# A change to a kernel

A Trainium2 kernel in raw Bass. Each change is traced through the code before it is run; then its result is given, and at the end why.

## The inputs

From the reference program:

~~~python
D_MODEL = 1024
BATCH = 1
SEQ = 256
DEPTH = 1
SSM_EXPAND = 2
SSM_D_INNER = SSM_EXPAND * D_MODEL
SSM_HEAD_DIM = 64
SSM_HEADS = SSM_D_INNER // SSM_HEAD_DIM
SSM_GROUPS = 4
SSM_STATE = 128
SSM_CONV = 4
SSM_CHUNK = 128
SSM_CONV_DIM = SSM_D_INNER + 2 * SSM_GROUPS * SSM_STATE
ATT_HEADS = 16
ATT_HEAD_DIM = 64
ATT_WIDTH = ATT_HEADS * ATT_HEAD_DIM
IDX_HEADS = 8
IDX_HEAD_DIM = 64
TOPK_MAX = 256
Q_BLOCK = 128
NEG_INF = -1e30
MEM_LEN = 256
X_HEADS = 4
X_HEAD_DIM = D_MODEL // X_HEADS
MOE_GROUPS = 4
MOE_EXPERTS_PER_GROUP = 8
MOE_EXPERTS = MOE_GROUPS * MOE_EXPERTS_PER_GROUP
MOE_TOPK = 2
MOE_HIDDEN = 512
EPS = 1e-6
IN_SPLIT_SIZES = (SSM_D_INNER, SSM_CONV_DIM, SSM_HEADS,
                  ATT_WIDTH, ATT_HEAD_DIM, ATT_HEAD_DIM,
                  IDX_HEADS * IDX_HEAD_DIM, IDX_HEAD_DIM, IDX_HEADS,
                  D_MODEL, D_MODEL)
D_IN_PROJ = sum(IN_SPLIT_SIZES)
kernel_name = "hybrid_ssd_dsa_hmoe_block"
~~~

The reference program's inputs, by name, type and shape:

~~~text
x: float32 [1, 256, 1024]
mem: float32 [1, 256, 1024]
norm_mix: float32 [1, 1024]
w_in: float32 [1, 1024, 8936]
conv_w: float32 [1, 3072, 4]
conv_b: float32 [1, 3072]
dt_bias: float32 [1, 32]
a_log: float32 [1, 32]
d_skip: float32 [1, 32]
ssm_norm: float32 [1, 2048]
w_ssm_out: float32 [1, 2048, 1024]
w_att_out: float32 [1, 1024, 1024]
w_mix_out: float32 [1, 1024, 1024]
norm_x: float32 [1, 1024]
norm_mem: float32 [1, 1024]
w_xq: float32 [1, 1024, 1024]
w_xkv: float32 [1, 1024, 2048]
w_xo: float32 [1, 1024, 1024]
norm_moe: float32 [1, 1024]
w_rg: float32 [1, 1024, 4]
b_rg: float32 [1, 4]
w_re: float32 [1, 1024, 32]
b_re: float32 [1, 32]
w_e_gate: float32 [1, 32, 1024, 512]
w_e_up: float32 [1, 32, 1024, 512]
w_e_down: float32 [1, 32, 512, 1024]
norm_final: float32 [1024]
~~~

## The kernel

This version passes the check below. Parts that the changes do not touch are left out, as marked.

~~~python
import concourse.bass as bass
from concourse import mybir
from contextlib import ExitStack
F32 = mybir.dt.float32
F32R = mybir.dt.float32r
I32 = mybir.dt.int32
ACT = mybir.ActivationFunctionType
ALU = mybir.AluOpType
AXX = mybir.AxisListType.X
P = 128
SEQ, D = 256, 1024
NT = SEQ // P
KT = D // P
EPS = 1e-6
D_INNER, N_STATE, N_GROUPS, SSM_HEADS, HEAD = 2048, 128, 4, 32, 64
CONV_K = 4
ATT_HEADS, IDX_HEADS, TOPK = 16, 8, 64
X_HEADS = 4
EXPERTS, GROUPS, PER_GROUP, HID = 32, 4, 8, 512
CAP = 64
PAIRS = EXPERTS // 2
MAX_PASSES = SEQ // CAP
NEG = -1e30
TAKEN = -3e38
# ... lines 25 to 31 stand in the diff
SM_V, SM_WI, SM_DT, TM_W = 0, 64, 72, 104
def hybrid_block(nc, x, mem, norm_mix, w_in, conv_w, conv_b, dt_bias, a_log, d_skip, ssm_norm,
                 w_ssm_out, w_att_out, w_mix_out, norm_x, norm_mem, w_xq, w_xkv, w_xo, norm_moe,
                 w_rg, b_rg, w_re, b_re, w_e_gate, w_e_up, w_e_down, norm_final, out):
    ctx = ExitStack()
    with ctx:
        def sb(name, shape, dt=F32):
            return ctx.enter_context(nc.sbuf_tensor(name, shape, dt))
        def sem(name):
            return ctx.enter_context(nc.semaphore(name))
        ctx.enter_context(nc.allow_non_contiguous_dma(reason="a few small parameter vectors"))
        KB = 1024
        sizes = (("raw", 40), ("hi", 24), ("zs", 16), ("gates", 16), ("xdt", 16), ("ys", 16), ("bc", 8), ("q", 8),
# ... lines 45 to 62 left out
        bc = place("bc", [P, 8, SEQ], "bc")
        a_hi = place("a_hi", [P, 8, SEQ], "bc", F32R)
        qT = place("qT", [P, 8, SEQ], "q")
        a_lo = place("a_lo", [P, 8, SEQ], "q", F32R)
        xres = place("xres", [P, NT, D], "x")
        u_lo = place("u_lo", [P, KT, SEQ], "x", F32R)
        u_hi = place("u_hi", [P, KT, SEQ], "u", F32R)
# ... lines 70 to 84 left out
        xn_lo = place("xn_lo", [P, NT, KT, P], "misc", F32R, skip=8 * KB)
        comb_all = place("comb_all", [P, NT, MAX_PASSES * EXPERTS], "misc", skip=16 * KB)
        small_tm = sb("small_tm", [P, NT, TM_W])
        work = place("work", [P, 12, 384], "work")
        m_lo = place("m_lo", [P, KT, SEQ], "work", F32R, skip=6 * KB)
# ... lines 90 to 93 left out
        prm = sb("prm", [P, 448])
        wr = sb("wr", [P, KT, 36])
        st = sb("st", [P, 480])
        flat_xdt = xdt[:, :, :].rearrange("p a b -> p (a b)")
        flat_ys = ysT[:, :, :].rearrange("p a b -> p (a b)")
        flat_work = work[:, :, :].rearrange("p a b -> p (a b)")
# ... lines 100 to 103 left out
        kxT = flat_xdt[:, 0:2048].rearrange("p (k t) -> p k t", k=KT)
        vx = memn
        xn1 = flat_ys[:, 2048:4096].rearrange("p (i d) -> p i d", i=NT)
        qxT = flat_ys[:, 0:2048].rearrange("p (k t) -> p k t", k=KT)
        xn2 = xn1
        tT = qxT
        cacc = flat_work[:, 0:1024].rearrange("p (n w) -> p n w", n=4)
        rel = flat_work[:, 1536:1536 + 1536].rearrange("p (n w) -> p n w", n=2)
        prob = work[:, 0:4, :]
        probT = work[:, 4:6, :]
        albi = flat_qi[:, 0:768].rearrange("p (h w) -> p h w", h=2)
        seg = work[:, 0:4, :]
        mdec = work[:, 4:8, :]
# ... lines 117 to 129 stand in the diff
        brt = prm[:, 248:284]
        rev4 = prm[:, 284:288]
        rev32 = prm[:, 288:320]
        dt = prm[:, 320:384].rearrange("p (i h) -> p i h", i=NT)
        dA = prm[:, 384:448].rearrange("p (i h) -> p i h", i=NT)
# ... lines 135 to 142 left out
        xg = place("xg", [P, KT, 4 * CAP], "ys", skip=8 * KB)
# ... lines 144 to 149 left out
        S = place("S", [P, NT, 4, CAP], "work", F32R)
        ST = [place(f"ST{o}", [P, NT, P], "work", F32R, skip=(2 + o) * KB) for o in range(2)]
        gain_f = flat_work[:, 1024:2048]
        junk = place("junk", [P, 4, 512], "misc")
        rt = flat_work[:, 3072:4096]
        bank = [ctx.enter_context(nc.psum_tensor(f"bank{i}", [P, 512], F32)) for i in range(8)]
        acc_bank = [[bank[0], bank[1]], [bank[6], bank[7]]]
        landed = [sem(f"landed{s}") for s in range(RING)]
        moe_landed = [[sem(f"moe_landed{s}_{h}") for h in range(2)] for s in range(MOE_SLOTS)]
# ... lines 159 to 167 stand in the diff
        gainf_in = sem("gainf_in")
        consts = sem("consts")
        pool_chain = sem("pool_chain")
# ... lines 171 to 175 left out
        xn_ready = sem("xn_ready")
        tr_ready = sem("tr_ready")
        tr_evac = sem("tr_evac")
# ... lines 179 to 212 left out
        xn_hi_done, xn_lo_done = sem("xn_hi_done"), sem("xn_lo_done")
        gate_used, up_used, down_used = sem("gate_used"), sem("up_used"), sem("down_used")
        residual_in = sem("residual_in")
# ... lines 216 to 222 stand in the diff
                 + [f"vx{c}{i}" for c in range(2) for i in range(NT)] + [f"qx{b}" for b in range(8)]
                 + [f"xo{c}{i}" for c in range(2) for i in range(NT)])
        STEP = {s: n for n, s in enumerate(steps)}
        by_dve = [s[:2] in ("ao", "so", "mo", "xo") for s in steps]
        by_conv = [s[:2] in ("bc", "xs") for s in steps]
        by_act = [not d and not c for d, c in zip(by_dve, by_conv)]
        CONV_0 = STEP["bc0"]
        bank_no = [(n - CONV_0) % 4 if by_conv[n] else n % 2 for n in range(len(steps))]
        def wait_evac(eng, name_or_n):
            n = STEP[name_or_n] if isinstance(name_or_n, str) else name_or_n
# ... lines 233 to 236 left out
            else:
                eng.wait_ge(evac_act, sum(by_act[:n + 1]))
        def cols(w, c0, n):
# ... lines 240 to 246 stand in the diff
                               ("vx", w_xkv, D, 2), ("qx", w_xq, 0, 4), ("xo", w_xo, 0, 2)):
            for j in range(n):
                if kind == "ao":
                    units.append((f"ao{j}", w[0, :, 256 * j:256 * j + 256].rearrange("(t p) n -> p t n", p=P), 8))
                elif kind == "so":
                    units.append((f"so{j}", w[0, :, P * j:P * j + P].rearrange("(t p) n -> p t n", p=P), 16))
                elif kind in ("vx", "mo", "xo"):
                    for half in range(2):
                        src = cols(w, c0 + 512 * j, 512)[:, 4 * half:4 * half + 4, :] if kind == "vx" \
                            else rows(w, half, 512 * j)
                        units.append((f"{kind}{j}{half}", src, 4))
                        LAST_STEP[f"{kind}{j}{half}"] = f"{kind}{j}{half}"
                else:
                    units.append((f"{kind}{j}", cols(w, c0 + 256 * j, 256), KT))
                if kind == "so":
                    LAST_STEP[f"so{j}"] = f"so{j}"
# ... lines 263 to 270 stand in the diff
            n = UN[name]
            return [w[:, 0:unit_len(n)].rearrange("p (t n) -> p t n", t=units[n][2])
                    for w in (hi_w[:, n % HI_RING, :], lo_w[:, n % RING, :])]
        FIRST_STEP = {f"{k}{2 * j}": f"{k}{j}" for k in ("qi", "bc", "xs", "q", "z", "g", "ao", "kx", "qx")
                      for j in range(8) if f"{k}{j}" in UN}
        FIRST_STEP.update({"k": "kk", "tm0": "tm"})
        FIRST_STEP.update({f"so{j}": f"so{j}" for j in range(8)})
        FIRST_STEP.update({f"{k}{j}{h}": f"{k}{j}{h}" for k in ("vx", "mo", "xo") for j in range(2) for h in range(2)})
        def landed_value(n):
            return 16 * (n // RING + 1) + (16 * (len(PIECES[n % RING]) - 1) if n % RING < len(PIECES) else 0)
        def wait_low(eng, n):
            eng.wait_ge(lo_done, n + 1)
        def wait_used(eng, n):
            eng.wait_ge(proj_ready, STEP[LAST_STEP[units[n][0]]] + 1)
        block = ctx.enter_context(nc.Block())
        @block.sync
        def _(sp):
            def load_half(s, e, w, h):
                t = HID * D // P // w.shape[3]
                src = w[0:1, bass.ds(e, 1), :, :].rearrange("o e (p t) n -> p (o e t) n", p=P)
                sp.dma_start(moe_slot[s][h][:, :].rearrange("p (t n) -> p t n", t=t // 2),
                             src[:, t // 2 * h:t // 2 * h + t // 2, :])\
# ... lines 293 to 296 left out
            small_dmas = [(prow[0:24, :], conv_b[0, :].rearrange("(b p) -> b p", p=P)),
                          (prow[24:40, :], ssm_norm[0, :].rearrange("(b p) -> b p", p=P)),
                          (cwrow, conv_w[0, :, :].rearrange("(b q) k -> b (q k)", q=P)),
# ... lines 300 to 307 stand in the diff
                          (wr[:, :, 0:4], w_rg[0, :, :].rearrange("(p t) n -> p t n", t=KT)),
                          (wr[:, :, 4:36], w_re[0, :, :].rearrange("(p t) n -> p t n", t=KT))]
# ... lines 310 to 316 stand in the diff
                dst = raw_w[:, n % RING, 0:unit_len(n)].rearrange("p (t n) -> p t n", t=k)
                if n < len(PIECES):
                    for d0, s0, w in PIECES[n]:
                        sp.dma_start(dst[:, :, d0:d0 + w], cols(w_in, s0, w)).then_inc(landed[n], 16)
                else:
                    sp.dma_start(dst, src).then_inc(landed[n % RING], 16)
                if n == 2:
                    for dst, src in small_dmas:
                        sp.dma_start(dst, src).then_inc(prm_in, 16)
                if name == "ao3":
# ... lines 327 to 336 stand in the diff
            def load_two(kind, pair, w, used, turns):
                for h in range(2):
                    sp.wait_ge(used, 2 * turns - 1 + h)
# ... lines 340 to 346 left out
            def rest_of_pass(first):
                with sp.Fori(0, PAIRS // 2 - 2) as j:
# ... lines 349 to 358 left out
            def load_over_ring(s, h, e, w, raw_slot=None, hi_slot=None):
                wait_used(sp, max(n for n in range(len(units)) if raw_slot == n % RING or hi_slot == n % HI_RING))
                load_half(s, e, w, h)
            load_over_ring(UP + 1, 0, 1, w_e_up, raw_slot=3)
            sp.wait_ge(xo_ready, 2 * X_HEADS)
# ... lines 364 to 370 left out
            sp.wait_ge(residual_in, 1)
            load_expert(GATE[1] + 1, 3, w_e_gate)
            rest_of_pass(0)
            sp.wait_ge(route_ready, 1)
# ... lines 375 to 382 left out
            for i in range(NT):
                sp.wait_ge(f_out, i + 1)
                sp.dma_start(out[0, P * i:P * i + P, :], outb[:, i, :]).then_inc(stored, 16)
            sp.wait_ge(stored, 16 * NT)
        @block.gpsimd
        def _(pool):
# ... lines 389 to 396 left out
            nc.gpsimd.memset(st[:, 470:474], 0.0).then_inc(ident_ready, 1)
# ... lines 398 to 407 left out
            nc.gpsimd.memset(st[:, 475:476], 0.0).then_inc(consts, 1)
# ... lines 409 to 466 left out
            gate_y(SSM_HEADS // 2 - 1)
        @block.scalar
        def _(act):
# ... lines 470 to 474 left out
            split = [0]
            def split_hi_through(n):
                while split[0] <= min(n, len(units) - 1):
                    m = split[0]
# ... lines 479 to 482 left out
                    nc.scalar.activation(hi_w[:, m % HI_RING, 0:w], raw_w[:, m % RING, 0:w], ACT.Copy)\
                        .then_inc(hi_done, 1)
                    split[0] += 1
            group = [0]
            def transposed_hi(dst):
# ... lines 488 to 496 stand in the diff
                for i in range(NT):
                    last = nc.scalar.activation(junk_to[:, i, :], src[:, i, :], ACT.Square,
                                                accum_out=st[:, 4 * n + i:4 * n + i + 1])
                last.then_inc(ssq_done, 1)
                if between is not None:
                    split_hi_through(between)
                act.wait_ge(ms_ready, n + 1)
                nc.scalar.activation(st[:, 4 * n + 2:4 * n + 4], st[:, 4 * n + 2:4 * n + 4], ACT.Sqrt)\
                    .then_inc(rstd_done, 1)
            def warm_sqrt():
                nc.scalar.activation(st[:, 474:475], st[:, 470:471], ACT.Sqrt)
            def norm_stats_by_tile(prefix, n, junk_to):
                warm_sqrt()
                for c in range(2):
                    for i in range(NT):
                        wait_evac(act, f"{prefix}{c}{i}")
                        k = 140 + 4 * (n - 2) + 2 * i + c
                        last = nc.scalar.activation(junk_to[:, i, 512 * c:512 * c + 512],
                                                    xres[:, i, 512 * c:512 * c + 512], ACT.Square,
                                                    accum_out=st[:, k:k + 1])
                        if c == 1:
                            last.then_inc(ssq_done, 1)
                        split_hi_through(UN[f"{prefix}00"] + 3 + 2 * c + i)
                        if c == 1:
                            act.wait_ge(ms_ready, 2 * n - 1 + i)
                            r = st[:, 4 * n + 2 + i:4 * n + 3 + i]
                            nc.scalar.activation(r, r, ACT.Sqrt).then_inc(rstd_done, 1)
            def evac(name, dst, scale=1.0, src=None):
                n = STEP[name]
                if name in FIRST_STEP:
                    split_hi_through(UN[FIRST_STEP[name]] + 2)
                act.wait_ge(proj_ready, n + 1)
                src = bank[bank_no[n]][:, 0:SEQ] if src is None else src
                nc.scalar.activation(dst, src, ACT.Copy, scale=scale).then_inc(evac_act, 1)
            act.wait_ge(ident_ready, 1)
            warm_sqrt()
            act.wait_ge(x_in, 32)
            norm_stats(0, xres, xn0)
            split_hi_through(0)
# ... lines 536 to 549 stand in the diff
            nc.scalar.activation(st[:, 160:224], st[:, 160:224], ACT.Exp).then_inc(dt_exp, 1)
            def relu(b):
                act.wait_ge(idx_ready, b + 1)
# ... lines 553 to 556 left out
            for b in range(4):
                evac(f"qi{b}", qiT[:, b, :])
# ... lines 559 to 561 left out
            xbc = [f"bc{b}" for b in range(8)] + [f"xs{b}" for b in range(16)]
            def conv_out(n):
                act.wait_ge(conv_done, n + 1)
                dst = bc[:, n, :] if n < 8 else ysT[:, n - 8, :]
                nc.scalar.activation(dst, cacc[:, n % 4, :], ACT.Silu).then_inc(conv_silu, 1)
# ... lines 567 to 595 left out
            def values_hi(b):
                act.wait_ge(pv_ready, b + 1)
                nc.scalar.activation(a_hi[:, b, :], bank[6 + b % 2][:, 0:SEQ], ACT.Copy).then_inc(pv_evac, 1)
# ... lines 599 to 658 left out
            for b in range(8):
                split_hi_through(UN[f"so{b}"] + 2)
                if b >= 1:
                    act.wait_ge(mix_ready, b)
                    nc.scalar.activation(a_hi[:, b - 1, :], mix_tmp[:, (b - 1) % 2, :], ACT.Copy).then_inc(mix_hi, 1)
            act.wait_ge(mix_ready, 8)
            nc.scalar.activation(a_hi[:, 7, :], mix_tmp[:, 1, :], ACT.Copy).then_inc(mix_hi, 1)
# ... lines 666 to 668 left out
            norm_stats_by_tile("mo", 2, xn1)
# ... lines 670 to 678 left out
            for h in range(X_HEADS):
                for i in range(NT):
# ... lines 681 to 684 left out
                    nc.scalar.activation(pX[:, 2 * (h % 2) + i, 0:256], bank[4 + i][:, 0:256], ACT.Exp,
                                         bias=st[:, 104 + n:105 + n],
                                         accum_out=st[:, 112 + n:113 + n]).then_inc(xexp_done, 1)
# ... lines 688 to 698 left out
            for i in range(NT):
                act.wait_ge(xn_ready, 7 + i)
# ... lines 701 to 709 left out
            def silu_and_y_hi(n, gates_seen):
# ... lines 711 to 713 left out
                for c in range(2):
                    nc.scalar.activation(y_pair_hi[:, c, :], bank[2 + c][:, :], ACT.Copy).then_inc(m_yhi, 1)
# ... lines 716 to 723 left out
            for i in range(NT):
                act.wait_ge(moe_done, i + 1)
                for c in range(2):
                    last = nc.scalar.activation(junk[:, 2 * i + c, :], acc_bank[i][c][:, :], ACT.Square,
                                                accum_out=st[:, 128 + 2 * i + c:129 + 2 * i + c])
                last.then_inc(f_ssq, 1)
            for i in range(NT):
                act.wait_ge(f_ms, i + 1)
                nc.scalar.activation(st[:, 136 + i:137 + i], st[:, 136 + i:137 + i], ACT.Sqrt).then_inc(f_rstd, 1)
        @block.vector
        def _(dve):
# ... lines 735 to 739 left out
            tt, ts_, stt = nc.vector.tensor_tensor, nc.vector.tensor_scalar, nc.vector.scalar_tensor_tensor
            group, split, split_groups = [0], [0], [0]
            def split_lo_through(n):
                while split[0] <= min(n, len(units) - 1):
                    m = split[0]
                    split[0] += 1
                    w = unit_len(m)
                    dve.wait_ge(hi_done, m + 1)
                    tt(lo_w[:, m % RING, 0:w], raw_w[:, m % RING, 0:w], hi_w[:, m % HI_RING, 0:w].bitcast(F32),
                       ALU.subtract).then_inc(lo_done, 1)
            def inverse_mean(dst, half0, half1):
                link(ts_(dst, half0, half1, 1.0 / D, ALU.add, ALU.mult))
                link(ts_(dst, dst, EPS, None, ALU.add))
                return nc.vector.reciprocal(dst, dst)
            def norm_rows(n, src, dst):
                dve.wait_ge(ssq_done, n + 1)
                c = 4 * n
# ... lines 757 to 786 stand in the diff
                    dve.wait_ge(tr_ready, g + 1)
                    tt(dstT[:, 4 * q:4 * q + 4, P * i:P * i + P],
# ... lines 789 to 797 stand in the diff
            dve.wait_ge(prm_tr, 1)
            nc.vector.tensor_copy(prm[:, 0:136], bank[4][:, 0:136]).then_inc(prm_ready, 1)
            nc.vector.tensor_copy(dskip, bank[5][:, 0:16]).then_inc(prm_ready, 1)
            wait_evac(dve, "tm1")
            r = st[:, 224:288].rearrange("p (i h) -> p i h", i=NT)
            e1 = st[:, 160:224].rearrange("p (i h) -> p i h", i=NT)
            e2 = st[:, 288:352].rearrange("p (i h) -> p i h", i=NT)
            z2 = st[:, 352:416].rearrange("p (i h) -> p i h", i=NT)
            hb = dtb.unsqueeze(1).to_broadcast([P, NT, SSM_HEADS])
            link(tt(r, small_tm[:, :, SM_DT - SM_V:SM_DT - SM_V + SSM_HEADS], hb, ALU.add))
            link(ts_(dt, r, 0.0, None, ALU.max))
            stt(e1, dt, -2.0, r, ALU.mult, ALU.add).then_inc(dt_exp_in, 1)
            dve.wait_ge(dt_exp_in, 1)
            dve.wait_ge(dt_exp, 1)
            link(ts_(e2, e1, 2.0, None, ALU.add))
# ... lines 813 to 815 left out
            link(ts_(e2, z2, 1.0 / 19, None, ALU.mult))
            for k in (17, 15, 13, 11, 9, 7, 5, 3):
                link(stt(e2, e2, 1.0 / k, z2, ALU.add, ALU.mult))
            link(stt(e2, e2, 1.0, e1, ALU.add, ALU.mult))
            link(stt(dt, e2, 2.0, dt, ALU.mult, ALU.add))
            stt(dA, dt, -1.0, alog.unsqueeze(1).to_broadcast([P, NT, SSM_HEADS]), ALU.mult, ALU.mult)\
                .then_inc(dt_ready, 1)
            link(ts_(small_tm[:, :, SM_WI - SM_V:SM_WI - SM_V + 8], small_tm[:, :, SM_WI - SM_V:SM_WI - SM_V + 8],
                     IDX_HEADS ** -0.5 * HEAD ** -0.5, None, ALU.mult))
            for b in range(4):
                split_lo_through(UN["qi0"] + 2 + b // 2)
                dve.wait_ge(idx_relu, b + 1)
                for a in range(2):
                    h = 2 * b + a
                    for i, (lo, hi) in enumerate(((0, 128), (128, 384))):
                        w = hi - lo
                        src = rel[:, b % 2, 128 * a:128 * a + 128] if i == 0 else \
# ... lines 833 to 838 left out
                nc.vector.tensor_copy(st[:, 472:473], st[:, 473:474]).then_inc(idx_used, 1)
# ... lines 840 to 848 left out
            def cb_out(g):
                dve.wait_ge(cb_ready, g + 1)
                ps = bank[4 + g % 2]
                tt(cbm[:, g, 0:128], ps[:, 0:128], tri[:, :], ALU.mult)
                nc.vector.tensor_copy(cbm[:, g, 128:256], ps[:, 128:256])
                tt(cbm[:, g, 256:384], ps[:, 256:384], tri[:, :], ALU.mult).then_inc(cb_done, 1)
# ... lines 855 to 862 left out
            for n in range(24):
# ... lines 864 to 866 left out
                ps, cbuf = bank[bank_no[CONV_0 + n]], cacc[:, n % 4, :]
# ... lines 868 to 879 left out
            for j in range(4):
# ... lines 881 to 884 left out
                if j == 1:
                    link(ts_(selm[:, :], isc[:, :], TAKEN, -1.0, ALU.is_equal, ALU.add))
                    stt(selm[:, :], selm[:, :], -NEG, caus[:, :], ALU.mult, ALU.add).then_inc(mask_ready, 1)
# ... lines 888 to 912 left out
            def sums(b):
                c = 80 + 4 * (b % 2)
                dve.wait_ge(exp_done, b + 1)
                nc.vector.reciprocal(st[:, c + 16:c + 20], st[:, c:c + 4]).then_inc(rcp_ready, 1)
# ... lines 917 to 944 left out
            def exponents(b):
# ... lines 946 to 950 left out
                for a in range(2):
# ... lines 952 to 955 left out
                    ts_(sg[:, 128:256], rr[:, 128:256], bias3[:, 1, h:h + 1], 0.0, ALU.add, ALU.min)
                    ts_(sg[:, 256:384], rr[:, 128:256], bias3[:, 2, h:h + 1], 0.0, ALU.add, ALU.min)\
                        .then_inc(seg_ready, 1)
            exponents(0)
            for b in range(16):
# ... lines 961 to 964 left out
                if b % 2 == 0:
                    split_lo_through(UN[f"g{b // 2}"] + 2)
# ... lines 967 to 971 left out
            split_lo_through(UN["ao0"] + 2)
# ... lines 973 to 975 left out
            def att_gate(b):
                n = STEP[f"ao{b}"]
                if b % 2 == 0:
                    split_lo_through(UN[f"ao{b // 2}"] + 2)
                dve.wait_ge(proj_ready, n + 1)
                tt(gates[:, 8 + b, :], bank[n % 2][:, 0:SEQ], gates[:, 8 + b, :], ALU.mult).then_inc(evac_dve, 1)
            for b in range(8):
                att_gate(b)
                if b == 1:
                    dve.wait_ge(ssq_mm, 16)
                    link(ts_(rs_bc, bank[2][:, 0:SEQ], 1.0 / D_INNER, EPS, ALU.mult, ALU.add))
                    nc.vector.reciprocal(rs_bc, rs_bc).then_inc(gn_ms, 1)
# ... lines 988 to 996 stand in the diff
                n = STEP[f"so{b}"]
                split_lo_through(UN[f"so{b}"] + 2)
                link(tt(gates[:, b, :], gates[:, b, :], rs_bc, ALU.mult))
# ... lines 1000 to 1009 left out
                tt(a_lo[:, b, :], m, a_hi[:, b, :].bitcast(F32), ALU.subtract).then_inc(mix_lo, 1)
            def residual_and_norm(prefix, nn, dst, between=None):
                split_lo_through(UN[f"{prefix}00"] + 2)
                for c in range(2):
                    for i in range(NT):
                        n = STEP[f"{prefix}{c}{i}"]
                        dve.wait_ge(proj_ready, n + 1)
                        d = xres[:, i, 512 * c:512 * c + 512]
                        tt(d, bank[n % 2][:, :], d, ALU.add).then_inc(evac_dve, 1)
                        split_lo_through(UN[f"{prefix}00"] + 3 + 2 * c + i)
                        if between is not None and c == 1 and i == 1:
                            between()
                        if c == 1:
                            wait_evac(dve, n)
                            dve.wait_ge(ssq_done, 2 * nn - 1 + i)
# ... lines 1025 to 1037 stand in the diff
            def cross_lo(h):
                for c in range(2):
                    b = 2 * h + c
                    dve.wait_ge(xo_evac, b + 1)
                    tt(a_lo[:, b, :], bank[6 + c][:, 0:SEQ], a_hi[:, b, :].bitcast(F32), ALU.subtract)\
                        .then_inc(xo_lo, 1)
            for h in range(X_HEADS):
                for i in range(NT):
                    n = NT * h + i
                    dve.wait_ge(xs_ready, n + 1)
                    nc.vector.tensor_reduce(out=st[:, 104 + n:105 + n], in_=bank[4 + i][:, 0:256], axis=AXX,
                                            op=ALU.max, negate=True).then_inc(xmx_ready, 1)
                for i in range(NT):
                    n = NT * h + i
                    dve.wait_ge(xexp_done, n + 1)
                    link(nc.vector.reciprocal(st[:, 120 + n:121 + n], st[:, 112 + n:113 + n]))
                    pb = pX[:, 2 * (h % 2) + i, 0:256]
                    ts_(pb, pb, st[:, 120 + n:121 + n], None, ALU.mult).then_inc(xpn_ready, 1)
# ... lines 1056 to 1063 left out
            residual_and_norm("xo", 3, xn2, lambda: columns_f32(0, g_moe, tT))
            columns_f32(1, g_moe, tT)
            iota_b = iota64[:, :].unsqueeze(1).to_broadcast([P, 4, CAP])
            def select(turn):
                for i in range(NT):
                    pc = pos_all[:, i, bass.ds(4 * turn, 4)].unsqueeze(2).to_broadcast([P, 4, CAP])
                    last = tt(S[:, i, :, :], iota_b, pc, ALU.is_equal)
                last.then_inc(m_sel, 1)
            def rows_lo(i):
                dve.wait_ge(xn_hi_done, i + 1)
                tt(xn_lo[:, i, :, :], xn2[:, i, :].rearrange("p (c k) -> p k c", k=KT), xn_hi[:, i, :, :].bitcast(F32),
                   ALU.subtract).then_inc(xn_lo_done, 1)
# ... lines 1076 to 1103 left out
            tt(ge, glog, over(gmx, GROUPS), ALU.subtract).then_inc(rexp_in, 1)
# ... lines 1105 to 1111 left out
            tt(dexp, v2, v1, ALU.subtract).then_inc(rexp_in, 1)
# ... lines 1113 to 1142 left out
            def gathered_out(turn):
                for q in range(4):
                    dve.wait_ge(m_gath, 4 * turn + q + 1)
                    gb = g_moe[:, 2 * q:2 * q + 2].unsqueeze(2).to_broadcast([P, 2, 4 * CAP])
# ... lines 1147 to 1156 left out
            def pair_of_experts(n, o, turn, scattered):
# ... lines 1158 to 1163 left out
                stt(hh, hs, slot_w[:, o:o + 1], bank[5][:, :], ALU.mult, ALU.mult).then_inc(m_h, 1)
# ... lines 1165 to 1168 left out
                for c in range(2):
                    dve.wait_ge(down_used, 2 * n + 2)
                    dve.wait_ge(m_yhi, 2 * n + 1 + c)
                    tt(y_pair_lo[:, c, :], bank[2 + c][:, :], y_pair_hi[:, c, :].bitcast(F32), ALU.subtract).then_inc(m_ylo, 1)
# ... lines 1173 to 1179 left out
            for i in range(NT):
                dve.wait_ge(f_ssq, i + 1)
                inverse_mean(st[:, 136 + i:137 + i], st[:, 128 + 2 * i:129 + 2 * i], st[:, 129 + 2 * i:130 + 2 * i])\
                    .then_inc(f_ms, 1)
            dve.wait_ge(gainf_in, 16)
            for i in range(NT):
                dve.wait_ge(f_rstd, i + 1)
                for c in range(2):
                    last = stt(outb[:, i, 512 * c:512 * c + 512], acc_bank[i][c][:, :], st[:, 136 + i:137 + i],
# ... lines 1189 to 1191 left out
        def _(pe):
            mm, tp = nc.tensor.matmul, nc.tensor.transpose
            group = [0]
            def use_unit(name):
                wait_low(pe, UN[name])
                return parts(name)
            def product(dst, left, right, first, last):
                mm(dst, left[0], right[0], start=first, stop=False)
# ... lines 1200 to 1211 stand in the diff
                    group[0] += 1
            def transposes(xn):
                for i in range(NT):
                    transposes_of(xn, i)
            def bank_of(name):
                n = STEP[name]
                before = [m for m in range(n) if bank_no[m] == bank_no[n]]
                if before:
                    wait_evac(pe, before[-1])
                return bank[bank_no[n]]
            def fm_step(name, w, c0, act_parts, nk=KT):
                b = bank_of(name)
                for k in range(nk):
                    last = product(b[:, 0:SEQ], [x[:, k, c0:c0 + P] for x in w], [x[:, k, :] for x in act_parts],
                                   k == 0, k == nk - 1)
                last.then_inc(proj_ready, 1)
            def tm_steps(prefix, c, act_parts, sem=None, halves=None):
                banks = {}
                for half in range(2):
                    w = use_unit(f"{prefix}{c}{half}")
                    if sem is not None:
                        pe.wait_ge(sem, halves[half])
                    for i in range(NT):
                        if half == 0:
                            banks[i] = bank_of(f"{prefix}{c}{i}")
# ... lines 1237 to 1239 left out
                        if half == 1:
                            last.then_inc(proj_ready, 1)
            pe.wait_ge(ident_ready, 1)
# ... lines 1243 to 1251 stand in the diff
                for k in range(KT):
# ... lines 1253 to 1258 stand in the diff
            tp(bank[4][:, 96:136], prow[:, :], ident[0:40, 0:40])
            mm(bank[5][:, 0:16], sel2[:, :], drow[:, :], start=True, stop=True).then_inc(prm_tr, 1)
            def indexer(b):
                wait_evac(pe, f"qi{b}")
# ... lines 1263 to 1270 left out
            for b in range(4):
                if b % 2 == 0:
                    w = use_unit(f"qi{b // 2}")
                fm_step(f"qi{b}", w, P * (b % 2), u_parts)
                if b >= 1:
                    indexer(b - 1)
            for b in range(8):
                if b % 2 == 0:
                    w = use_unit(f"bc{b // 2}")
                fm_step(f"bc{b}", w, P * (b % 2), u_parts)
                if b == 0:
                    indexer(3)
            for b in range(16):
                if b % 2 == 0:
                    w = use_unit(f"xs{b // 2}")
                fm_step(f"xs{b}", w, P * (b % 2), u_parts)
# ... lines 1287 to 1412 left out
            pe.wait_ge(tr_evac, 8)
# ... lines 1414 to 1418 left out
                tm_steps("mo", c, a_parts, mix_lo, (4, 8))
# ... lines 1420 to 1422 left out
            pe.wait_ge(tr_evac, 12)
# ... lines 1424 to 1459 left out
                                  start=(m == 0), stop=(m == 1))
                    last.then_inc(xo_ready, 1)
            for c in range(2):
# ... lines 1463 to 1469 stand in the diff
                              start=(k == 0), stop=(k == KT - 1))
            last.then_inc(rl_ready, 1)
            wait_evac(pe, "xo11")
            def residual_sum(i, c):
                return mm(acc_bank[i][c][:, :], ident[:, :], xres[:, i, 512 * c:512 * c + 512], start=True,
# ... lines 1475 to 1485 left out
            def gather(turn):
                pe.wait_ge(m_sel, turn + 1)
                for q in range(4):
                    if q >= 2:
                        pe.wait_ge(m_xg, 4 * turn + q - 1)
                    for k in (2 * q, 2 * q + 1):
                        for i in range(NT):
                            for part in (xn_hi, xn_lo):
                                last = mm(bank[2 + q % 2][:, 256 * (k % 2):256 * (k % 2) + 256], part[:, i, k, :], S[:, i, :, :],
                                          start=(i == 0 and part is xn_hi), stop=(i == NT - 1 and part is xn_lo))
                    last.then_inc(m_gath, 1)
            def first_layer(ps, slot, o, turns, used):
# ... lines 1498 to 1591 left out
~~~

## The check

Each version is built for the chip and then run in the instruction-level simulator with its race detector on. The run must end, and the outputs must be finite and agree with the reference within bounds. A version can fail by a data race, a semaphore race, a deadlock, NaN or inf, wrong values, a read of memory that it has not written, or a refusal by the build. The simulator fills memory that was never written with NaN and refuses most reads of bytes that still belong to an earlier tile.

## Change 1, to the kernel above

~~~diff
--- before.py
+++ after.py
@@ -25,7 +25,7 @@
 UNIT = 2048
 RING = 5
 HI_RING = 3
-N_PRM = 13
+N_PRM = 11
 MOE_SLOTS = 8
 C_Z, C_XS, C_B, C_C = 0, 2048, 4096, 4608
 C_DT, C_Q, C_K, C_V, C_QI, C_KI, C_WI, C_GS, C_GA = 5120, 5152, 6176, 6240, 6304, 6816, 6880, 6888, 7912
@@ -117,13 +117,13 @@
         ysq = flat_work[:, 3072:3072 + 512].rearrange("p (n w) -> p n w", n=2)
         pX = flat_work[:, 0:2048].rearrange("p (n w) -> p n w", n=4)
         pXT = flat_work[:, 2048:3072].rearrange("p (n w) -> p n w", n=2)
-        tr_tmp = flat_work[:, 3584:4608].rearrange("p (n w) -> p n w", n=2)
+        gain_row = flat_work[:, 3584:4608]
         mix_tmp = flat_work[:, 512:1024].rearrange("p (n w) -> p n w", n=2)
         rs_bc = flat_work[:, 0:256]
         cw = prm[:, 0:96].rearrange("p (k b) -> p k b", k=CONV_K)
         cbias = prm[:, 96:120]
         sgain = prm[:, 120:136]
-        g_mix, g_mem, g_x, g_moe = (prm[:, 136 + 8 * i:144 + 8 * i] for i in range(4))
+        g_moe = prm[:, 136:144]
         dskip = prm[:, 168:184]
         dtb = prm[:, 184:216]
         alog = prm[:, 216:248]
@@ -159,9 +159,8 @@
         hi_done = sem("hi_done")
         lo_done = sem("lo_done")
         x_in = sem("x_in")
-        gmix_in = sem("gmix_in")
+        gain_in = sem("gain_in")
         ident_ready = sem("ident_ready")
-        tr_gain = sem("tr_gain")
         tr_hi = sem("tr_hi")
         mem_in = sem("mem_in")
         prm_in = sem("prm_in")
@@ -216,7 +215,7 @@
         moe_done, f_ssq, f_ms, f_rstd, f_out, stored = (
             sem(n) for n in ("moe_done", "f_ssq", "f_ms", "f_rstd", "f_out", "stored"))
         GATE, UP, DOWN = (0, 6), 2, 4
-        steps = (["k", "ki", "tm0", "tm1"] + [f"qi{b}" for b in range(4)] + [f"bc{b}" for b in range(8)]
+        steps = (["tm0", "tm1", "k", "ki"] + [f"qi{b}" for b in range(4)] + [f"bc{b}" for b in range(8)]
                  + [f"xs{b}" for b in range(16)] + [f"q{b}" for b in range(8)] + [f"z{b}" for b in range(16)]
                  + [f"g{b}" for b in range(16)] + [f"ao{b}" for b in range(8)] + [f"so{b}" for b in range(8)]
                  + [f"kx{b}" for b in range(8)] + [f"mo{c}{i}" for c in range(2) for i in range(NT)]
@@ -240,7 +239,7 @@
             return w[0, :, c0:c0 + n].rearrange("(p t) n -> p t n", t=KT)
         def rows(w, half, c0):
             return w[0, 512 * half:512 * half + 512, c0:c0 + 512].rearrange("(t p) n -> p t n", p=P)
-        units, LAST_STEP = [("kk", None, KT), ("tm", None, KT)], {"kk": "ki", "tm": "tm1"}
+        units, LAST_STEP = [("tm", None, KT), ("kk", None, KT)], {"kk": "ki", "tm": "tm1"}
         for kind, w, c0, n in (("qi", w_in, C_QI, 2), ("bc", w_in, C_B, 4), ("xs", w_in, C_XS, 8), ("q", w_in, C_Q, 4),
                                ("z", w_in, C_Z, 8), ("g", w_in, C_GS, 8), ("ao", w_att_out, 0, 4),
                                ("so", w_ssm_out, 0, 8), ("kx", w_xkv, 0, 4), ("mo", w_mix_out, 0, 2),
@@ -263,8 +262,8 @@
                 elif kind not in ("vx", "mo", "xo"):
                     LAST_STEP[f"{kind}{j}"] = f"{kind}{2 * j + 1}"
         UN = {u[0]: n for n, u in enumerate(units)}
-        PIECES = [[(0, C_K, HEAD), (HEAD, C_K, HEAD), (2 * HEAD, C_KI, HEAD), (3 * HEAD, C_KI, HEAD)],
-                  [(SM_V, C_V, HEAD), (SM_WI, C_WI, IDX_HEADS), (SM_DT, C_DT, SSM_HEADS)]]
+        PIECES = [[(SM_V, C_V, HEAD), (SM_WI, C_WI, IDX_HEADS), (SM_DT, C_DT, SSM_HEADS)],
+                  [(0, C_K, HEAD), (HEAD, C_K, HEAD), (2 * HEAD, C_KI, HEAD), (3 * HEAD, C_KI, HEAD)]]
         def unit_len(n):
             return KT * TM_W if n == UN["tm"] else UNIT
         def parts(name):
@@ -300,8 +299,6 @@
                           (drow[:, :], d_skip[0, :].rearrange("(b a) -> a b", a=2)),
                           (dtb, dt_bias[0:1, :].to_broadcast([P, SSM_HEADS])),
                           (alog, a_log[0:1, :].to_broadcast([P, SSM_HEADS])),
-                          (g_mem, norm_mem[0, :].rearrange("(p t) -> p t", t=KT)),
-                          (g_x, norm_x[0, :].rearrange("(p t) -> p t", t=KT)),
                           (g_moe, norm_moe[0, :].rearrange("(p t) -> p t", t=KT)),
                           (brt[:, 0:4], b_rg[0:1, :].to_broadcast([P, GROUPS])),
                           (brt[:, 4:36], b_re[0:1, :].to_broadcast([P, EXPERTS])),
@@ -310,7 +307,7 @@
             assert len(small_dmas) == N_PRM
             for i in range(NT):
                 sp.dma_start(xres[:, i, :], x[0, P * i:P * i + P, :]).then_inc(x_in, 16)
-            sp.dma_start(g_mix, norm_mix[0, :].rearrange("(p t) -> p t", t=KT)).then_inc(gmix_in, 16)
+            sp.dma_start(gain_row, norm_mix[0:1, :].to_broadcast([P, D])).then_inc(gain_in, 16)
             for n, (name, src, k) in enumerate(units):
                 if n >= RING:
                     wait_used(sp, n - RING)
@@ -327,10 +324,15 @@
                     sp.wait_ge(y_ready, 16)
                     for i in range(NT):
                         sp.dma_start(memx[:, i, :], mem[0, P * i:P * i + P, :]).then_inc(mem_in, 16)
+                    sp.wait_ge(xn_ready, 2)
+                    sp.dma_start(gain_row, norm_mem[0:1, :].to_broadcast([P, D])).then_inc(gain_in, 16)
                 if name == "so4":
                     sp.wait_ge(proj_ready, STEP["g15"] + 1)
                     for i in range(NT):
                         sp.dma_start(xres[:, i, :], x[0, P * i:P * i + P, :]).then_inc(x_in, 16)
+                if name == "mo00":
+                    sp.wait_ge(xn_ready, 4)
+                    sp.dma_start(gain_row, norm_x[0:1, :].to_broadcast([P, D])).then_inc(gain_in, 16)
                 if name == "qx2":
                     load_expert(GATE[0], 0, w_e_gate)
                     load_expert(GATE[0] + 1, 1, w_e_gate)
@@ -488,9 +490,9 @@
                 for i in range(NT):
                     for q in range(2):
                         g = group[0]
-                        act.wait_ge(tr_gain, g + 1)
+                        act.wait_ge(tr_ready, g + 1)
                         nc.scalar.activation(dst[:, 4 * q:4 * q + 4, P * i:P * i + P],
-                                             tr_tmp[:, g % 2, :].rearrange("p (k t) -> p k t", k=4), ACT.Copy)\
+                                             bank[2 + g % 2][:, :].rearrange("p (k t) -> p k t", k=4), ACT.Copy)\
                             .then_inc(tr_hi, 1)
                         group[0] += 1
             def norm_stats(n, src, junk_to, between=None):
@@ -536,14 +538,14 @@
             transposed_hi(u_hi)
             split_hi_through(2)
             act.wait_ge(consts, 1)
+            for i in range(NT):
+                n = STEP[f"tm{i}"]
+                evac(f"tm{i}", small_tm[:, i, :], src=bank[n % 2][:, 0:TM_W])
             for name, d in (("k", kz), ("ki", kiz)):
                 n = STEP[name]
                 act.wait_ge(proj_ready, n + 1)
                 nc.scalar.activation(d[0:64, 0, :], bank[n % 2][0:64, 0:SEQ], ACT.Copy)
                 nc.scalar.activation(d[64:128, 1, :], bank[n % 2][64:128, 0:SEQ], ACT.Copy).then_inc(evac_act, 1)
-            for i in range(NT):
-                n = STEP[f"tm{i}"]
-                evac(f"tm{i}", small_tm[:, i, :], src=bank[n % 2][:, 0:TM_W])
             act.wait_ge(prm_in, 16 * N_PRM)
             nc.scalar.activation(alog, alog, ACT.Exp)
             act.wait_ge(dt_exp_in, 1)
@@ -757,30 +759,19 @@
                 link(ts_(st[:, c + 2:c + 4], st[:, c:c + 2], 1.0 / D, EPS, ALU.mult, ALU.add))
                 nc.vector.reciprocal(st[:, c + 2:c + 4], st[:, c + 2:c + 4]).then_inc(ms_ready, 1)
                 dve.wait_ge(rstd_done, n + 1)
+                dve.wait_ge(gain_in, 16 * n + 16)
                 for i in range(NT):
-                    ts_(dst[:, i, :], src[:, i, :], st[:, c + 2 + i:c + 3 + i], None, ALU.mult).then_inc(xn_ready, 1)
-            def columns_of(i, gain, hiT, loT, tiles=1):
-                def low(i, q, g):
-                    dve.wait_ge(tr_hi, g + 1)
-                    blk = (slice(None), slice(4 * q, 4 * q + 4), slice(P * i, P * i + P))
-                    tt(loT[blk], tr_tmp[:, g % 2, :].rearrange("p (k t) -> p k t", k=4), hiT[blk].bitcast(F32),
-                       ALU.subtract).then_inc(tr_evac, 1)
-                before = None
+                    stt(dst[:, i, :], src[:, i, :], st[:, c + 2 + i:c + 3 + i], gain_row, ALU.mult, ALU.mult)\
+                        .then_inc(xn_ready, 1)
+            def columns_of(i, hiT, loT, tiles=1):
                 for ii in range(i, i + tiles):
                     for q in range(2):
                         g = group[0]
-                        dve.wait_ge(tr_ready, g + 1)
-                        if g >= 2:
-                            dve.wait_ge(tr_evac, g - 1)
-                        ps = bank[2 + g % 2][:, :].rearrange("p (k t) -> p k t", k=4)
-                        gb = gain[:, 4 * q:4 * q + 4].unsqueeze(2).to_broadcast([P, 4, P])
-                        tt(tr_tmp[:, g % 2, :].rearrange("p (k t) -> p k t", k=4), ps, gb, ALU.mult)\
-                            .then_inc(tr_gain, 1)
-                        if before is not None:
-                            low(*before)
-                        before = (ii, q, g)
+                        dve.wait_ge(tr_hi, g + 1)
+                        blk = (slice(None), slice(4 * q, 4 * q + 4), slice(P * ii, P * ii + P))
+                        tt(loT[blk], bank[2 + g % 2][:, :].rearrange("p (k t) -> p k t", k=4), hiT[blk].bitcast(F32),
+                           ALU.subtract).then_inc(tr_evac, 1)
                         group[0] += 1
-                low(*before)
             def columns_f32(i, gain, dstT):
                 for q in range(2):
                     g = group[0]
@@ -789,9 +780,10 @@
                        bank[2 + g % 2][:, :].rearrange("p (k t) -> p k t", k=4),
                        gain[:, 4 * q:4 * q + 4].unsqueeze(2).to_broadcast([P, 4, P]), ALU.mult).then_inc(tr_evac, 1)
                     group[0] += 1
-            dve.wait_ge(gmix_in, 16)
             norm_rows(0, xres, xn0)
-            columns_of(0, g_mix, u_hi, u_lo, NT)
+            split_lo_through(0)
+            dve.wait_ge(xn_ready, NT)
+            columns_of(0, u_hi, u_lo, NT)
             split_lo_through(2)
             dve.wait_ge(consts, 1)
             dve.wait_ge(prm_in, 16 * N_PRM)
@@ -988,9 +980,9 @@
                 if b == 3:
                     norm_rows(1, memx, memn)
                 if b == 5:
-                    columns_of(0, g_mem, u_hi, m_lo)
+                    columns_of(0, u_hi, m_lo)
                 if b == 7:
-                    columns_of(1, g_mem, u_hi, m_lo)
+                    columns_of(1, u_hi, m_lo)
             dve.wait_ge(gn_rstd, 1)
             dve.wait_ge(gsig, 2)
             for b in range(8):
@@ -1025,13 +1017,17 @@
                             r, k = st[:, 4 * nn + 2 + i:4 * nn + 3 + i], 140 + 4 * (nn - 2) + 2 * i
                             inverse_mean(r, st[:, k:k + 1], st[:, k + 1:k + 2]).then_inc(ms_ready, 1)
                             dve.wait_ge(rstd_done, 2 * nn - 1 + i)
-                            ts_(dst[:, i, :], xres[:, i, :], r, None, ALU.mult).then_inc(xn_ready, 1)
+                            if prefix == "mo":
+                                dve.wait_ge(gain_in, 48)
+                                stt(dst[:, i, :], xres[:, i, :], r, gain_row, ALU.mult, ALU.mult).then_inc(xn_ready, 1)
+                            else:
+                                ts_(dst[:, i, :], xres[:, i, :], r, None, ALU.mult).then_inc(xn_ready, 1)
             for j in range(4):
                 split_lo_through(UN[f"kx{j}"] + 2)
             dve.wait_ge(x_in, 64)
             residual_and_norm("mo", 2, xn1)
             split_lo_through(UN["vx10"])
-            columns_of(0, g_x, a_hi, a_lo, NT)
+            columns_of(0, a_hi, a_lo, NT)
             split_lo_through(UN["qx0"])
             for j in range(4):
                 split_lo_through(UN[f"qx{j}"] + 2)
@@ -1200,12 +1196,12 @@
                 mm(dst, left[0], right[1], start=False, stop=False)
                 return mm(dst, left[1], right[0], start=False, stop=last)
             u_parts, m_parts, a_parts, y_parts = (u_hi, u_lo), (u_hi, m_lo), (a_hi, a_lo), (y_hi, y_lo)
-            def transposes_of(xn, i, split=True):
+            def transposes_of(xn, i):
                 pe.wait_ge(xn_ready, group[0] // 2 + 1)
                 for q in range(2):
                     g = group[0]
                     if g >= 2:
-                        pe.wait_ge(tr_gain if split else tr_evac, g - 1)
+                        pe.wait_ge(tr_evac, g - 1)
                     for k in range(4):
                         last = tp(bank[2 + g % 2][:, P * k:P * k + P], xn[:, i, 4 * q + k::KT], ident[:, :])
                     last.then_inc(tr_ready, 1)
@@ -1243,9 +1239,6 @@
             transposes(xn0)
             pe.wait_ge(consts, 1)
             pe.wait_ge(tr_evac, 4)
-            w = use_unit("kk")
-            fm_step("k", w, 0, u_parts)
-            fm_step("ki", w, P, u_parts)
             w = use_unit("tm")
             for i in range(NT):
                 b = bank_of(f"tm{i}")
@@ -1253,6 +1246,9 @@
                     last = product(b[:, 0:TM_W], [x[:, k, P * i:P * i + P] for x in u_parts],
                                    [x[:, k, :] for x in w], k == 0, k == KT - 1)
                 last.then_inc(proj_ready, 1)
+            w = use_unit("kk")
+            fm_step("k", w, 0, u_parts)
+            fm_step("ki", w, P, u_parts)
             pe.wait_ge(prm_in, 16 * N_PRM)
             for k in range(CONV_K):
                 tp(bank[4][:, 24 * k:24 * k + 24], cwrow[:, k::CONV_K], ident[0:24, 0:24])
@@ -1463,7 +1459,7 @@
                 tm_steps("xo", c, a_parts, xo_lo, (4, 8))
             pe.wait_ge(xexp_done, 8)
             for i in range(NT):
-                transposes_of(xn2, i, split=False)
+                transposes_of(xn2, i)
                 pe.wait_ge(tr_evac, 14 + 2 * i)
                 for k in range(KT):
                     last = mm(bank[4][:, 36 * i:36 * i + 36], tT[:, k, P * i:P * i + P], wr[:, k, :],
~~~

### Trace

1. The diff, in order.
- `N_PRM` goes from 13 to 11.
- `tr_tmp` becomes `gain_row` on the same `flat_work[:, 3584:4608]`; `g_moe` moves to `prm[:, 136:144]` and the other gain columns go.
- `gmix_in` and `tr_gain` go; `gain_in` appears.
- `steps`, `units` and `PIECES` put tm before kk.
- Two small DMAs are removed. Broadcast gain DMAs are issued at the start, at "ao3" and at "mo00".
- ACT `transposed_hi` reads banks 2/3 after `tr_ready`, and tm is evacuated before k/ki.
- DVE `norm_rows` and the "mo" norm multiply by `gain_row`; `columns_of` keeps only the low part. `split_lo_through(0)` and `wait_ge(xn_ready, NT)` are added.
- PE transposes wait on `tr_evac`, and the tm matmuls precede kk.

2. Constants. `small_dmas` loses exactly `g_mem` and `g_x`, 13 - 2 = 11, so the assert and `prm_in` at 176 agree. `g_moe` occupies columns 136 to 143; the PSUM copy writes 0:136 and `dskip` starts at 168. DVE waits for `prm_in` before any use of it. No overlap.

3. Do the swapped units land whole? Unit 0 has three pieces of widths 64, 8 and 32, filling 104 = `TM_W`. `landed_value(0)` is 16 + 32 = 48, three increments; `landed_value(1)` is 16 + 48 = 64, four. Unit 5 gives 32 + 32 = 64 = 48 + 16. Unit 6 gives 32 + 48 = 80 = 64 + 16. The tm length is found by name, 8 × 104 = 832. Counts match.

4. Step numbers and banks. tm0, tm1, k, ki are 0 to 3, on banks 0, 1, 0, 1. PE issues tm0, tm1, k, ki, and ACT evacuates in that order, each raising `evac_act` once. `bank_of("k")` waits for evac 1, and qi0 on bank 0 waits for 3. `CONV_0` stays 8. The printed `wait_evac(dve, "tm1")` now means 2 and `small_tm` is then complete. `indexer` waits for a qi evacuation, which comes after k and ki on ACT's FIFO.

5. Can the shorter early split starve anyone? `evac("tm0")` calls `split_hi_through(0 + 2)`, already done. Unit 3, formerly split there, is now split at qi0, by `split_hi_through(2 + 2)`. Unit 3 takes hi slot 0 (tm, used at `proj_ready` 2) and unit 4 slot 1 (kk, used at 4). ACT has passed ki, so both are free. PE needs only unit 2 for qi0 and qi1, and DVE split through 2 earlier. DVE asks for unit 3 only in its qi loop, after ACT's `dt_exp`; ACT then runs `evac("qi0")` without depending on that loop first. `wait_used` for n = 5 waits on `proj_ready` 2, n = 6 on 4. No cycle.

6. Start of DVE. `norm_rows(0)` waits for `gain_in` 16, and SP issues that DMA right after x. Next, `split_lo_through(0)` needs `hi_done` 1; ACT runs `split_hi_through(0)` after its norm and before `transposed_hi`, so it does not need DVE's columns. Does `columns_of` overwrite `xres`, since `u_lo` shares "x"? Yes, but `dve.wait_ge(xn_ready, NT)` orders both stt reads first, and ACT's Square reads ended before `ssq_done`. The alias is closed by that added wait.

7. Transpose loop, g = 0 to 3. PE writes bank 2, raises `tr_ready` 1, then bank 3, `tr_ready` 2. ACT reads bank 2 after 1 and raises `tr_hi` 1; DVE reads bank 2 after that and raises `tr_evac` 1. PE at g = 2 waits for `tr_evac` 1, at g = 3 for 2. Thus PE never writes while either reader is there. The Trainium skill's PSUM page says even ACT and DVE reads of one bank collide; `tr_hi` separates those, while ACT's next read is of the other bank. `blk` uses `ii`, so tile 1 goes to columns 128 to 255.

8. Middle, g = 4 to 7. PE g = 4 and 5 need `tr_evac` 3 and 4, already met. DVE at b == 5 waits for `tr_hi` 5 and 6; g = 6 and 7 need `tr_evac` 5 and 6, which b == 5 supplies. b == 7 takes the rest. Bank 2 was also read for `rs_bc` at b == 1; PE's write follows `xn_ready` 3 from b == 3. The removed tr_gain also guarded later writes to banks 2/3; the printed waits `tr_evac` 8 and 12 follow. PE's exact placement in 1287 to 1412 is unprinted.

9. Last groups. For xn1, g = 8 to 11 need `tr_evac` 7 to 10; DVE's `columns_of` with NT supplies 9 onward after ACT's `tr_hi`, and ACT needs only PE. For xn2, `columns_f32` raises `tr_evac` 13 to 16; the wait `14 + 2 * i` is met by 14 and 16. ACT does not take part there, and the g = 12 wait on 11 is satisfied.

10. Did tr_gain order ACT's writes to `u_hi` or `a_hi`? PE matmuls complete in program order per the TensorE page, so `tr_ready` implies earlier readers on PE are finished. DVE's reads of `a_hi` end before `mix_lo` 8, on which the mo matmuls wait. Ordered.

11. `gain_row` lifetime. The initial DMA has no predecessor, and its readers end at `xn_ready` 2. The second is issued after `y_ready` 16 and `xn_ready` 2, and DVE waits for 32 in `norm_rows(1)`. The third follows `xn_ready` 4, and "mo" waits for 48. Each DMA follows a DVE step which had waited for the earlier one, so no mixed increments meet a wait. Full multiples of 16 mean data landed.

12. Does another alias cross those periods? `rel` is 1536:3072, `mdec` 1536:3072, `ysq` 3072:3584, `m_lo` 1536:3584 (6 KiB skip, 2048 words), `mix_tmp` 512:1024; none enters 3584:4608. `rt` does, but only in routing, after the mo norm. Unprinted users of rows 9 to 11 would have to end by `y_ready` 16; nothing printed shows one.

13. Could SP block? At ao3 the `xn_ready` 2 wait was met long before. At mo00, `xn_ready` 4 needs att_gate up to b == 3, with ao0 and ao1 already loaded, and `gain_in` 32 issued earlier by SP at ao3. The mo norm needs mo00 to mo11, issued afterwards without needing that norm. No cycle.

14. Values. Transposes pick d = 8p + 4q + k and the old gain column was (p t) at the same d, so multiplying by `gain_row[d]` before transposing gives the same product. The stt operands are fp32 `[P, 1024]` tensors and a `[P, 1]` scalar, legal in SBUF; all start at partition 0. ACT and DVE take high and residual from the same PSUM data, both legal readers.

15. Weighing: no fault follows. The riskiest new access is the second `gain_row` DMA, ordered by `y_ready` 16 and `xn_ready` 2; next is `u_lo` over `xres`, closed by `dve.wait_ge(xn_ready, NT)`. Remaining doubt lies in unprinted users of the work buffer. The forecast is a pass.

Verdict before the run: it passes the check (chance of passing: 85 in 100).

### Result

The version passed the check. It also gave the right result on a Trainium2 chip.

## Why change 1 passed

A near version failed with a data race:

~~~text
RaceCondition: Single-core race (core 0)
WRITE(u_lo_63) without proper synchronization with prior op READ(xres_62) which is DVE instruction #4, but this WRITE is only synchronized with DVE instructions through #3.
Prior Instruction I-1877 : DVE TensorScalarPtr out=[dt.float32@xdt_55_set+1024:[[4096, 128], [1, 1024]]] in=[dt.float32@xres_62_set+1024:[[2048, 128], [1, 1024]], dt.float32@st_set+3:[[480, 128], [1, 1]], dt.float32@work_94_set+3584:[[4608, 128], [1, 1024]]] op0=AluOpType.mult reverse0=False op1=AluOpType.mult reverse1=False apply_transpose=False is_tensor_scalar_addr=False is_scalar_tensor_tensor=True is_tensor_tensor_scan=False negate_second_output=False  update:S[xn_ready]++1
[cut]
~~~

From that version to this one:

~~~diff
--- before.py
+++ after.py
@@ -783,4 +783,5 @@
             norm_rows(0, xres, xn0)
             split_lo_through(0)
+            dve.wait_ge(xn_ready, NT)
             columns_of(0, u_hi, u_lo, NT)
             split_lo_through(2)
~~~

The tightest place is the start of DVE's work. `u_lo` and `xres` share the "x" region, and without the added wait nothing shows that `norm_rows(0, xres, xn0)` has finished reading `xres` when `columns_of` begins writing `u_lo`.

The near version lacks only `dve.wait_ge(xn_ready, NT)`. The message names the read: the tile-1 multiply, with `xres` at +1024, scalar `st` +3 and `gain_row` at `work` +3584. It is DVE instruction #4, while the write is ordered only through #3.

The code explains that number. PE's tile-0 transposes need `xn_ready` 1, so `tr_hi` 1 and 2 prove only the tile-0 multiply complete. The `u_lo` write for q = 1 of tile 0 covers words from 1024 up, inside `xres` tile 1; it is likely the write reported. `split_lo_through(0)` between them adds no wait on the tile-1 multiply.

The deciding rule comes from the message: being earlier on DVE does not count as synchronisation. The VectorE page warns of same-engine read-after-write, not of this write-after-read, and no chip run of the near version is shown, so its effect there is not known. The added wait for 2 covers both reads. This version passed both simulator and chip.

The trace in hindsight. Step 6 decided it: it found the `u_lo` over `xres` alias and the added wait that closes it, and the near run confirms the pair of tensors.

Step 13 is false in a detail: "The mo norm needs mo00 to mo11, issued afterwards". The `if name == "mo00"` block follows that unit's own DMA, so mo00 is issued before the `xn_ready` 4 wait; only mo01, mo10 and mo11 come after. No cycle arises either way.

Steps 8 and 12 leaned on left-out lines, for PE's placement and for other users of the work buffer. The result settles both doubts for this version in the check.

To carry over. When a change removes a stage between a norm and writes into a buffer aliasing the norm's source, check that each overwriting instruction is ordered after the read of every tile that it overlaps, since a chain through another engine's first tile proves only that tile complete.
